# Hybrid decoder block: state-space, selected attention, memory attention and product-key experts

A Trainium2 kernel in Tile, and a series of changes to it. Each change is traced through the code, then its result is given.

The kernel runs one block over 512 tokens: input projections on TE in split float32r (high and low parts, three passes), then attention per head with masks from an indexer, a chunked state-space scan, attention over a memory, and a layer of product-key experts. In the scan, `prep` builds a decay matrix `E` for each of four groups and four chunks of 128 tokens, and `finish` multiplies it with the inputs into PSUM. For the experts, the weights of the first 384 tokens are spread into a dense table by one-hot matmuls and stored in `wd`, while the last 128 tokens gather their rows by index. Work tiles come from pools whose tags rotate through a fixed number of slots. Semaphores generated from each tile's reads and writes order the engines, and pools opened and closed in stages share the SBUF.

## The inputs

The reference program's inputs, by name, type and shape:

~~~text
x: float32 [1, 512, 1024]
mem: float32 [1, 256, 1024]
positions: int32 [1, 512]
norm_mix_g: float32 [1, 1024]
w_in: float32 [1, 1024, 9060]
conv_w: float32 [1, 4, 1, 3072]
conv_b: float32 [1, 3072]
dt_bias: float32 [1, 32]
a_log: float32 [1, 32]
d_skip: float32 [1, 32]
ssd_norm_g: float32 [1, 2048]
w_attn_branch: float32 [1, 1024, 1024]
w_ssd_branch: float32 [1, 2048, 1024]
w_out: float32 [1, 1024, 1024]
norm_cross_g: float32 [1, 1024]
norm_mem_g: float32 [1, 1024]
w_cross_q: float32 [1, 1024, 1024]
w_cross_kv: float32 [1, 1024, 2048]
w_cross_out: float32 [1, 1024, 1024]
norm_ffn_g: float32 [1, 1024]
w_peer_q: float32 [1, 1024, 2048]
peer_sub_keys: float32 [1, 8, 2, 128, 128]
peer_u: float32 [1, 16384, 1024]
peer_v: float32 [1, 16384, 1024]
norm_final_g: float32 [1024]
~~~

## The kernel

This version passes the check below. Parts that the changes do not touch are left out, as marked.

~~~python
import math
from contextlib import ExitStack
import numpy as np
import concourse.bass as bass
import concourse.tile as tile
from concourse import mybir
from concourse._compat import with_exitstack
F32 = mybir.dt.float32
R = mybir.dt.float32r
F16 = mybir.dt.float16
BF = mybir.dt.bfloat16
I32 = mybir.dt.int32
U32 = mybir.dt.uint32
AF = mybir.ActivationFunctionType
OP = mybir.AluOpType
AX = mybir.AxisListType
PSUM = bass.MemoryType.PSUM
DRAM = bass.MemoryType.DRAM
T = 512
D = 1024
KC = 8
NEG = -1.0e38
TAKEN = -3.0e38
LIMIT = -2.0e38
EPS = 1e-6
PC = {}
# ... lines 27 to 31 left out
NPRM = _at
CC = {}
# ... lines 34 to 38 left out
NCST = _at
CH_IQ, CH_MISC, CH_K, CH_V, CH_XBC, CH_Q, CH_Z, CH_G = 0, 2, 3, 5, 7, 31, 39, 55
N_CH = 71
N_KEPT = 64
DENSE = 384
NTB = DENSE // 128
TG = 16
A8 = 8
P1G, P2G = 2, 0
NEARLY = 2
DELAY = 3
@with_exitstack
def tile_hybrid(ctx, tc, xT, memT, pos, prm, cst, win, wab, wsb, wou, wcq, wckv, wco, wpq, subk, uT, utab, vtab,
                gffn, gfin, out):
    nc = tc.nc
    V, S, G, TE, SY = nc.vector, nc.scalar, nc.gpsimd, nc.tensor, nc.sync
    const = ctx.enter_context(tc.tile_pool(name="const", bufs=1))
    dram = ctx.enter_context(tc.tile_pool(name="dram", bufs=1, space=DRAM))
    cs = const.tile([128, NCST], F32, name="cs")
    pr = const.tile([128, NPRM], F32, name="pr")
    ones = const.tile([128, 128], F32, name="ones")
    onet = const.tile([128, 1], F32, name="onet")
    zero4 = const.tile([128, 4], F32, name="zero4")
    def cc(n, w=None):
        return cs[:, CC[n]:CC[n] + (w or 128)]
    def pc(n, j=0):
        return pr[:, PC[n] + j:PC[n] + j + 1]
# ... lines 66 to 68 left out
    def split(hi, lo, src, lo_eng=None):
        S.copy(hi, src)
        return (lo_eng or V).tensor_tensor(lo, src, hi.bitcast(F32), op=OP.subtract)
    def rsqrt_small(pool, ss, n, scale):
        v = pool.tile([128, 4], F32, name="rq_v", tag="rq_v", bufs=2)[:, :n]
        yi = pool.tile([128, 4], I32, name="rq_i", tag="rq_i", bufs=2)[:, :n]
        q = pool.tile([128, 4], F32, name="rq_q", tag="rq_q", bufs=2)[:, :n]
        V.tensor_scalar(v, ss, scale, EPS, op0=OP.mult, op1=OP.add)
        V.tensor_scalar(yi, v.bitcast(I32), -0.5, 1597463007.0, op0=OP.mult, op1=OP.add)
        y = yi.bitcast(F32)
        for _ in range(3):
            V.tensor_tensor(q, y, y, op=OP.mult)
            V.scalar_tensor_tensor(q, q, -0.5, v, op0=OP.mult, op1=OP.mult)
            V.scalar_tensor_tensor(y, q, 1.5, y, op0=OP.add, op1=OP.mult)
        return y
# ... lines 84 to 88 left out
    wp = pre.enter_context(tc.tile_pool(name="wp", bufs=2))
    sl = pre.enter_context(tc.tile_pool(name="sl", bufs=6))
    pp = pre.enter_context(tc.tile_pool(name="pp", bufs=3, space=PSUM))
    def slot(name, dt=F32):
        return sl.tile([128, KC, T], dt, name=name, tag="slot")
    def psum(tag="mm", name=None):
        return pp.tile([128, 512], F32, name=name or tag, tag=tag, bufs={"mm": 3, "sm": 3, "ac": 2}[tag])
    def wtile(src, eng=None):
        raw = wp.tile([128, KC, 128], F32, name="wr", tag="wr", bufs=3)
        SY.dma_start(raw, src)
        hi = wp.tile([128, KC, 128], R, name="wh", tag="wh")
        lo = wp.tile([128, KC, 128], R, name="wl", tag="wl")
        split(hi, lo, raw, eng or G)
        return hi, lo
    def mm3(ps, w, xh, xl, n=T, m=128, first=True, last=True, late_xl=False):
        hi, lo = w
        a, b, c = (hi, xh), (hi, xl), (lo, xh)
        order = [(*p, k) for k in range(KC) for p in (a, b)] + [(*c, k) for k in range(KC)]
        if late_xl:
            order = [(*p, k) for p in (a, c, b) for k in range(KC)]
        for i, (w_, x_, k) in enumerate(order):
            TE.matmul(ps[:m, :n], w_[:, k, :m], x_[:, k, :n], start=first and i == 0,
                      stop=last and i == len(order) - 1)
    def square(src, n, eng=None):
        sq = gen("sq")[:, :n]
        if eng is None:
            S.activation(sq, src, AF.Square)
        else:
            eng.tensor_tensor(sq, src, src, op=OP.mult)
        return sq
    def sum_small(ps, sq, n, first=True, last=True):
        nb = n // 128
        if first:
            TE.matmul(ps[:, :nb], ones, zero4[:, :nb], start=True, stop=False)
        for b in range(nb):
            TE.matmul(ps[:, b:b + 1], sq[:, b * 128:(b + 1) * 128], ones[:, 0:1], start=False,
                      stop=last and b == nb - 1)
    def add_square(acc, src, n, first):
        if first:
            S.activation(acc, src, AF.Square)
        else:
            V.tensor_tensor(acc, acc, square(src, n), op=OP.add)
    def rsqrt_bc(ss, n, width):
        return bcast(rsqrt_small(const, ss[:, :n // 128], n // 128, 1.0 / width), n)
    def bcast(y, n):
        pb = psum("sm", "ps_rs")
        for b in range(n // 128):
            TE.matmul(pb[:, b * 128:(b + 1) * 128], y[:, b:b + 1].to_broadcast([128, 128]), ident,
                      start=True, stop=True)
        return pb[:, :n]
    def norm_chunk(k, src, gname, H, L, n, rs):
        t = gen("nt")[:, :n]
        V.scalar_tensor_tensor(t, src, pc(gname, k), rs, op0=OP.mult, op1=OP.mult)
        split(H[:, k, :n], L[:, k, :n], t)
    atx = ExitStack()
    at = atx.enter_context(tc.tile_pool(name="at", bufs=1))
    wkA = ExitStack()
    wk = wkA.enter_context(tc.tile_pool(name="wk", bufs=2))
    GEN = {"gen": 11}
    def gen(name, dt=F32, p=128):
        tag = name if name in GEN else "gen"
        return wk.tile([p, T], dt, name=name, tag=tag, bufs=GEN[tag])
    x_sb = slot("x_sb")
# ... lines 152 to 154 left out
    for k in range(KC):
        SY.dma_start(x_sb[:, k, :], xT[:, k, :])
        x_k = x_sb[:, k, :]
        if k == 1:
            early.append(wtile(win[0], V))
        S.activation(gH[:, k, :], x_k, AF.Copy, scale=pc("g_mix", k))
        V.scalar_tensor_tensor(gL[:, k, :], x_k, pc("g_mix", k), gH[:, k, :].bitcast(F32),
                               op0=OP.mult, op1=OP.subtract)
        if k == 0:
            ssx = gen("ssx")
# ... lines 165 to 167 left out
        if k == 5:
            SY.dma_start(cs, cst)
            posi = gen("posi", I32)
            SY.dma_start(posi, bass.AP(tensor=pos.tensor, offset=pos.offset, ap=[[0, 128], [1, T]]))
    ss = psum("ac", "ss")
    early += [wtile(win[1]), wtile(win[2])]
    posf = gen("posf")
    V.tensor_copy(posf, posi)
    trig = {}
    def tables(j, nm):
# ... lines 178 to 186 left out
        for c in (c1, c2, c3):
            V.scalar_tensor_tensor(ang, kk, -c, ang, op0=OP.mult, op1=OP.add)
        V.tensor_scalar(ang, ang, -3.1415925, 3.1415925, op0=OP.max, op1=OP.min)
        sn = wk.tile([128, T], F32, name=f"sin_{nm}", bufs=1)
        co = wk.tile([128, T], F32, name=f"cos_{nm}", bufs=1)
        S.activation(sn, ang, AF.Sin)
        S.activation(co, ang, AF.Sin, scale=0.5)
        V.tensor_tensor(co, co, co, op=OP.mult)
        V.tensor_scalar(co, co, -2.0, 1.0, op0=OP.mult, op1=OP.add)
        trig[nm] = (co, sn)
    iq = [wk.tile([128, T], F32, name=f"iq{c}", bufs=1) for c in range(2)]
    kT = [wk.tile([128, T], F32, name=f"kT{c}", bufs=1) for c in range(2)]
    raw = []
    for c in range(4):
        if c == 3:
            early.append(wtile(win[CH_K]))
        raw.append(psum("mm", "ps_in"))
        mm3(raw[c], early[c], gH, gL)
        if c == 0:
# ... lines 206 to 223 left out
    def proj(ch, m=128):
        ps = psum("mm", "ps_in")
        mm3(ps, wtile(win[ch]), aH, aL, m=m)
        return ps
    def rope(ps, dst, kind, p=128):
        co, sn = trig[kind]
        if ps is not None:
            S.copy(dst[:p], ps[:p])
        t = gen("rp_t")
        blocks = [(0, 64)] if kind == "q" else [(o, o + 64) for o in range(0, p, 64)]
        for o, _ in blocks:
            V.tensor_tensor(t[o:o + 32], dst[o + 32:o + 64], sn[o + 32:o + 64], op=OP.mult)
            V.tensor_tensor(t[o + 32:o + 64], dst[o:o + 32], sn[o:o + 32], op=OP.mult)
        e = blocks[-1][1]
        V.tensor_tensor(dst[:e], dst[:e], co[:e], op=OP.mult)
        V.tensor_tensor(dst[:e], dst[:e], t[:e], op=OP.add)
    ik = wk.tile([128, T], F32, name="ik", bufs=1)
# ... lines 241 to 249 left out
    iw = wk.tile([128, 4, 4], F32, name="iw", bufs=1)
    vt = wk.tile([128, 4, 256], F32, name="vt", bufs=1)
    masks = [None] + [wk.tile([128, (b + 1) * 128], BF, name=f"mask{b}", bufs=1) for b in range(1, 4)]
    def choose():
# ... lines 254 to 257 left out
        for b in range(1, 4):
            n = (b + 1) * 128
            sc = wk.tile([128, T], F32, name="sc", tag="sc", bufs=2)
            for h in range(4):
                p0 = 64 * (h % 2)
                ps = psum("sm", "ps_ix")
                TE.matmul(ps[:, :n], iq[h // 2][p0:p0 + 64, b * 128:(b + 1) * 128], ik[p0:p0 + 64, :n],
                          start=True, stop=True)
                rl = gen("rl")
                S.activation(rl[:, :n], ps[:, :n], AF.Relu)
# ... lines 268 to 274 left out
            m8 = wk.tile([128, 16, 8], F32, name="m8", tag="m8", bufs=2)
# ... lines 276 to 280 left out
    def steps():
        ST = at.tile([64, T], F32, name="ST")
        ab = gen("ab", p=32)
        S.activation(ab, dx, AF.Abs)
        S.activation(ab, ab, AF.Exp, scale=-1.0)
        S.activation(ab, ab, AF.Ln, bias=onet[:32])
        V.scalar_tensor_tensor(ST[0:32], dx, 0.0, ab, op0=OP.max, op1=OP.add)
        na = at.tile([32, 1], F32, name="na")
        S.activation(na, pr[:32, PC["a_log"]:PC["a_log"] + 1], AF.Exp)
        V.tensor_scalar(na, na, -1.0, None, op0=OP.mult)
        V.tensor_scalar(ST[32:64], ST[0:32], na, None, op0=OP.mult)
        yield
        ps_dt = psum("sm", "ps_dt")
        for c in range(4):
            TE.transpose(ps_dt[:, c * 64:(c + 1) * 64], ST[:, c * 128:(c + 1) * 128], ident[:64, :64])
        dtm = at.tile([128, 4, 64], F32, name="dtm")
        V.tensor_copy(dtm.rearrange("p a b -> p (a b)"), ps_dt[:, :256])
        adt = at.tile([128, 128], F32, name="adt")
        V.tensor_copy(adt.rearrange("p (a b) -> p a b", a=4), dtm[:, :, 32:64])
        yield
        ps_a = psum("sm", "ps_a")
        TE.matmul(ps_a[:, :128], tri, adt, start=True, stop=True)
        acs = at.tile([128, 4, 32], F32, name="acs")
        V.tensor_copy(acs.rearrange("p a b -> p (a b)"), ps_a[:, :128])
        one1 = at.tile([128, 128], F32, name="one1")
        V.memset(one1, 1.0)
        ps_t = psum("sm", "ps_t")
        TE.matmul(ps_t[:, :128], one1, adt, start=True, stop=True)
        dte = at.tile([128, 4, 32], F32, name="dte")
        cdec = at.tile([128, 4, 32], F32, name="cdec")
        V.tensor_tensor(dte, ps_t[:, :128].rearrange("p (a b) -> p a b", a=4), acs, op=OP.subtract)
        S.activation(dte, dte, AF.Exp)
        S.activation(cdec.rearrange("p a b -> p (a b)"), ps_t[:, :128], AF.Exp)
        yield
        ps_at = psum("sm", "ps_at")
        for c in range(4):
            TE.transpose(ps_at[:32, c * 128:(c + 1) * 128], acs[:, c, :], ident)
        acT = gen("acT", p=32)
        V.tensor_copy(acT, ps_at[:32])
        acd = dram.tile([32, T], F32, name="acd")
        SY.dma_start(acd, acT)
        made.append((dtm, acs, dte, cdec, acd))
        yield
    made = []
    stepper = steps()
    chooser = choose()
    def choose_some(n):
        for _ in range(n):
            next(chooser, None)
    for c in range(2):
        if c == 0:
            rope(None, kT[0], "q")
        else:
            rope(proj(CH_K + c), kT[c], "q")
    for c in range(2):
        ps = proj(CH_V + c)
# ... lines 337 to 339 left out
        for b in range(4):
            TE.transpose(ps2[:, b * 128:(b + 1) * 128], vT[:, b * 128:(b + 1) * 128], ident)
        S.copy(vt[:, :, c * 128:(c + 1) * 128], ps2.rearrange("p (a b) -> p a b", a=4))
    xs = [slot("xs0"), slot("xs1")]
    def xchunk(j):
        return xs[j // 8][:, j % 8, :]
    bT = [at.tile([128, T], F32, name=f"bT{g}") for g in range(4)]
    cT = [at.tile([128, T], F32, name=f"cT{g}") for g in range(4)]
    def conv(j, dst):
        ps = proj(CH_XBC + j)
        t = gen("cv")
        cw = PC["conv_w"] + 4 * j
        S.activation(t, ps, AF.Identity, bias=pc("conv_b", j), scale=pr[:, cw + 3:cw + 4])
        for k in range(1, 4):
            V.scalar_tensor_tensor(t[:, k:], ps[:, :T - k], pr[:, cw + 3 - k:cw + 4 - k], t[:, k:],
                                   op0=OP.mult, op1=OP.add)
        S.activation(dst, t, AF.Silu)
        if j:
            choose_some(3)
    zd = dram.tile([16, 128, T], F32, name="zd")
    gad = dram.tile([16, 128, T], F32, name="gad")
    def spill(ch, dst, func):
        ps = proj(ch)
        t = gen("spill")
        S.activation(t, ps, func, scale=0.5 if func == AF.Tanh else 1.0)
        S.dma_start(dst, t)
    for g in range(4):
        for j in range(4):
            conv(4 * g + j, xchunk(4 * g + j))
            spill(CH_Z + 4 * g + j, zd[4 * g + j], AF.Silu)
            if 4 * g + j:
                next(stepper, None)
        conv(16 + g, bT[g])
        conv(20 + g, cT[g])
    choose_some(100)
    dtm, acs, dte, cdec, acd = made[0]
    oH, oL = slot("oH", R), slot("oL", R)
    for h in range(8):
        kv = h // 4
        qT = gen("qT")
        rope(proj(CH_Q + h), qT, "q")
        po = psum("ac", "po")
        for b in range(4):
            n = (b + 1) * 128
            ps = psum("sm", "ps_l")
            TE.matmul(ps[:, :n], qT[:, b * 128:(b + 1) * 128], kT[kv][:, :n], start=True, stop=True)
            lg = gen("lg")
            st = wk.tile([128, 4], F32, name="st", tag="st", bufs=8)
            V.tensor_tensor_reduce(lg[:, :n], ps[:, :n], masks[b] if b else cneg, 1.0, -3.0e38, OP.add, OP.max,
                                   accum_out=st[:, 0:1])
            sc_ = 128 ** -0.5
            V.tensor_scalar(st[:, 1:2], st[:, 0:1], -sc_, None, op0=OP.mult)
            S.activation(lg[:, :n], lg[:, :n], AF.Exp, bias=st[:, 1:2], scale=sc_, accum_out=st[:, 2:3])
            V.reciprocal(st[:, 3:4], st[:, 2:3])
            V.tensor_scalar(lg[:, :n], lg[:, :n], st[:, 3:4], None, op0=OP.mult)
            pt_ps = psum("sm", "pt_ps")
            for s in range(b + 1):
                TE.transpose(pt_ps[:, s * 128:(s + 1) * 128], lg[:, s * 128:(s + 1) * 128], ident)
            pt = gen("pt")
            S.copy(pt[:, :n], pt_ps[:, :n])
            for s in range(b + 1):
                TE.matmul(po[:, b * 128:(b + 1) * 128], vt[:, s, kv * 128:(kv + 1) * 128],
                          pt[:, s * 128:(s + 1) * 128], start=s == 0, stop=s == b)
        split(oH[:, h, :], oL[:, h, :], po)
        spill(CH_G + h, gad[h], AF.Tanh)
    wkA.close()
    wkB = ExitStack()
    wk = wkB.enter_context(tc.tile_pool(name="wkb", bufs=2, reuse_waits="tile"))
    GEN.update(gen=3, z=2, th=1)
    def prep(g, c):
        cols = slice(c * 128, (c + 1) * 128)
        acb = wk.tile([128, 8, 128], F32, name="acb", tag="acb")
        SY.dma_start(acb, bass.AP(tensor=acd.tensor, offset=acd.offset + g * 8 * T + c * 128,
                                  ap=[[0, 128], [T, 8], [1, 128]]))
        ea = None
        if c > 0:
            ea = wk.tile([128, 4, 128], F32, name="ea", tag="ea")
            for u in range(2):
                SY.dma_start(ea[64 * u:64 * u + 64],
                             bass.AP(tensor=acd.tensor, offset=acd.offset + (g * 8 + u) * T + c * 128,
                                     ap=[[0, 64], [2 * T, 4], [1, 128]]))
        pcb = psum("sm", "pcb")
        TE.matmul(pcb[:, :128], bT[g][:, cols], cT[g][:, cols], start=True, stop=True)
        if c < 3:
            TE.transpose(pcb[:, 128:256], bT[g][:, cols], ident)
        px = psum("sm", "px")
        for j in range(4):
            TE.transpose(px[:, j * 128:(j + 1) * 128], xchunk(4 * g + j)[:, cols], ident)
        E = wk.tile([128, 8, 128], F32, name="E", tag="E")
        for h in range(8):
            V.tensor_scalar(E[:, h, :], acb[:, h, :], acs[:, c, g * 8 + h:g * 8 + h + 1], 0.0,
                            op0=OP.subtract, op1=OP.min)
        cbm = wk.tile([128, 128], F32, name="cbm", tag="cbm")
        V.tensor_tensor(cbm, pcb[:, :128], tri, op=OP.mult)
        S.activation(E, E, AF.Exp)
        xdt = wk.tile([128, 8, 64], F32, name="xdt", tag="xdt")
        V.tensor_tensor(xdt, px.rearrange("p (h d) -> p h d", h=8),
                        dtm[:, c, g * 8:g * 8 + 8, None].to_broadcast([128, 8, 64]), op=OP.mult)
        if c > 0:
            S.activation(ea, ea, AF.Exp)
        bt = xde = None
        if c < 3:
            bt = wk.tile([128, 128], F32, name="bt", tag="bt")
            S.copy(bt, pcb[:, 128:256])
            xde = wk.tile([128, 8, 64], F32, name="xde", tag="xde")
            G.tensor_tensor(xde, xdt, dte[:, c, g * 8:g * 8 + 8, None].to_broadcast([128, 8, 64]), op=OP.mult)
        G.tensor_tensor(E[:, :5], E[:, :5], cbm[:, None, :].to_broadcast([128, 5, 128]), op=OP.mult)
        V.tensor_tensor(E[:, 5:], E[:, 5:], cbm[:, None, :].to_broadcast([128, 3, 128]), op=OP.mult)
        return E, xdt, ea, bt, xde
    def finish(g, c, made, state):
        E, xdt, ea, bt, xde = made
        cols = slice(c * 128, (c + 1) * 128)
        yt = wk.tile([128, 4, 128], F32, name="yt", tag="yt")
        if c > 0:
            pf = psum("sm", "pf")
            for j in range(4):
                TE.matmul(pf[:, j * 128:(j + 1) * 128], state[:, j * 128:(j + 1) * 128], cT[g][:, cols],
                          start=True, stop=True)
            V.tensor_tensor(yt, pf.rearrange("p (a b) -> p a b", a=4), ea, op=OP.mult)
        ns = None
        if c < 3:
            pst = psum("ac", "pst")
            TE.matmul(pst, bt, xde.rearrange("p h d -> p (h d)"), start=True, stop=True)
            ns = wk.tile([128, 512], F32, name="state", tag="state")
            if c == 0:
                S.copy(ns, pst)
            else:
                V.tensor_tensor(ns.rearrange("p (h d) -> p h d", h=8), state.rearrange("p (h d) -> p h d", h=8),
                                cdec[:, c, g * 8:g * 8 + 8, None].to_broadcast([128, 8, 64]), op=OP.mult)
                V.tensor_tensor(ns, ns, pst, op=OP.add)
        py = psum("ac", "py")
        for j in range(4):
            for u in range(2):
                TE.matmul(py[64 * u:64 * u + 64, j * 128:(j + 1) * 128], xdt[:, 2 * j + u, :],
                          E[:, 2 * j + u, :], start=True, stop=True)
        if c > 0:
            V.tensor_tensor(yt, yt, py.rearrange("p (a b) -> p a b", a=4), op=OP.add)
        else:
            S.copy(yt, py.rearrange("p (a b) -> p a b", a=4))
        for j in range(4):
            xc = xchunk(4 * g + j)[:, cols]
            V.scalar_tensor_tensor(xc, xc, pc("d_skip", 4 * g + j), yt[:, j, :], op0=OP.mult, op1=OP.add)
        return ns
    ssy = const.tile([128, T], F32, name="ssy", tag="rsf")
    def ygate(m):
        z = gen("z")
        SY.dma_start(z, zd[m])
        y = xchunk(m)
        (V if m >= 12 else G).tensor_tensor(y, y, z, op=OP.mult)
        add_square(ssy, y, T, m == 0)
    def attn_out(m):
        th = gen("th")
        SY.dma_start(th, gad[m])
        psa = psum("mm", "psa")
        mm3(psa, wtile(wab[m]), oH, oL)
        V.scalar_tensor_tensor(t1[:, m, :], th, 1.0, psa, op0=OP.add, op1=OP.mult)
    def mem_chunk(k):
        me = wk.tile([128, 256], F32, name="me", tag="me", bufs=2)
        SY.dma_start(me, memT[:, k, :])
        return me
    todo = [(g, c) for g in range(4) for c in range(4)]
    made = prep(0, 0)
    state = None
    for i, (g, c) in enumerate(todo):
# ... lines 504 to 506 left out
        else:
            if i == 8:
# ... lines 509 to 511 left out
                ssm = at.tile([128, 256], F32, name="ssm")
# ... lines 513 to 516 left out
            if i == 12:
                ps = psum("sm", "ss_m")
                sum_small(ps, ssm, 256)
                rsm = at.tile([128, 256], F32, name="rsm")
# ... lines 521 to 534 left out
    tp = right.enter_context(tc.tile_pool(name="tp", bufs=1, side="right", reuse_waits="tile"))
    s2 = pre.enter_context(tc.tile_pool(name="s2", bufs=2, reuse_waits="tile"))
    def slot2(name, dt=F32):
        return s2.tile([128, KC, T], dt, name=name, tag="slot2")
    wkC = ExitStack()
    wk = wkC.enter_context(tc.tile_pool(name="wkc", bufs=2, reuse_waits="tile"))
# ... lines 541 to 544 left out
    def ysplit(m):
        y = xchunk(m)
        hi, lo = yH[m // 8][:, m % 8, :], yL[m // 8][:, m % 8, :]
        S.activation(hi, y, AF.Copy, scale=pc("g_ssd", m))
        V.scalar_tensor_tensor(lo, y, pc("g_ssd", m), hi.bitcast(F32), op0=OP.mult, op1=OP.subtract)
# ... lines 550 to 552 left out
    def mem_kv(m):
        ps = psum("mm", "ps_kv")
        mm3(ps, wtile(wckv[m]), meH, meL, n=256)
        if m < 8:
            S.copy(kkT[:, m, :], ps[:, :256])
        else:
            vT = gen("vvT")[:, :256]
            S.copy(vT, ps[:, :256])
            ps2 = psum("sm", "ps_vv")
            for i in range(2):
                TE.transpose(ps2[:, i * 128:(i + 1) * 128], vT[:, i * 128:(i + 1) * 128], ident)
            V.tensor_copy(kkv[:, m - 8, 256:512], ps2[:, :256])
    split_order = [8, 9, 10, 11, 0, 1, 2, 3, 4, 5, 6, 7, 12, 13, 14, 15]
    for m in range(12):
# ... lines 567 to 572 left out
        if m == 10:
            rsy = const.tile([128, T], F32, name="rsy", tag="rsf")
# ... lines 575 to 587 left out
    h1 = tp.tile([128, KC, T], F32, name="h1")
    ss = psum("ac", "ss")
    sh = const.tile([128, T], F32, name="sh1", tag="rsf")
# ... lines 591 to 605 left out
    rs = wk.tile([128, T], F32, name="rs_c", bufs=1)
# ... lines 607 to 610 left out
    for h in range(4):
        qc = wk.tile([128, 2, T], F32, name="qc", tag="qc", bufs=2)
# ... lines 613 to 616 left out
        pt = wk.tile([128, 2, T], F32, name="ptc", tag="ptc", bufs=1)
        for b in range(4):
# ... lines 619 to 622 left out
            st = wk.tile([128, 4], F32, name="stc", tag="stc", bufs=8)
# ... lines 624 to 635 left out
        for i in range(2):
            ps = psum("sm", "ps_co")
            for mc in range(2):
                TE.matmul(ps, kkv[:, 2 * h + i, 256 + mc * 128:384 + mc * 128], pt[:, mc, :],
                          start=mc == 0, stop=mc == 1)
            split(xH[:, 2 * h + i, :], xL[:, 2 * h + i, :], ps)
    ss = psum("ac", "ss")
    sh = const.tile([128, T], F32, name="sh2", tag="rsf")
    for m in range(8):
# ... lines 645 to 649 left out
        else:
            sum_small(ss, sh, T, True, False)
            sum_small(ss, square(h1[:, m, :], T), T, False, True)
    y = rsqrt_small(const, ss[:, :4], 4, 1.0 / D)
    wkC.close()
    pre.close()
    pw = ctx.enter_context(tc.tile_pool(name="pw", bufs=1, reuse_waits="tile"))
    fH = pw.tile([128, KC, T], R, name="fH")
    fL = pw.tile([128, KC, T], R, name="fL")
    htm = pw.tile([128, 4, D], F32, name="htm")
    afg = pw.tile([128, D], F32, name="afg")
    acc = pw.tile([128, D], F32, name="acc")
    gidx = pw.tile([128, 128], I32, name="gidx")
    gwt = pw.tile([128, 128], F32, name="gwt")
    gdot = pw.tile([128, 128], F32, name="gdot")
    up = ctx.enter_context(tc.tile_pool(name="up", bufs=2, reuse_waits="tile"))
    gp = ctx.enter_context(tc.tile_pool(name="gp", bufs=7, reuse_waits="tile"))
    wd = dram.tile([DENSE // TG, 128, 128 * TG], F32, name="wd")
    gd = dram.tile([N_KEPT, 128, DENSE], F32, name="gd")
    pq = ctx.enter_context(tc.tile_pool(name="pq", bufs=3, space=PSUM, reuse_waits="tile"))
    def psum(tag="mm", name=None):
        return pq.tile([128, 512], F32, name=name or tag, tag=tag, bufs={"mm": 2, "sm": 6}[tag])
    se2 = ExitStack()
    sq = se2.enter_context(tc.tile_pool(name="sq", bufs=2, reuse_waits="tile"))
    slA, slB, slW = (sq.tile([128, 4, 128], F32, name=n, bufs=1) for n in ("slA", "slB", "slW"))
# ... lines 675 to 681 left out
    for k in range(KC):
        t = gp.tile([128, D], F32, name="ft", tag="gr")[:, :T]
        V.scalar_tensor_tensor(t, h1[:, k, :], pc("g_ffn", k), rsf, op0=OP.mult, op1=OP.mult)
        split(fH[:, k, :], fL[:, k, :], t, G if k % 2 else V)
    gb = gp.tile([128, D], F32, name="gb", tag="gr")
# ... lines 687 to 690 left out
    sp = se1.enter_context(tc.tile_pool(name="sp", bufs=2, side="right", reuse_waits="tile"))
    sk = sp.tile([128, 16, 128], F32, name="sk", bufs=1)
    SY.dma_start(sk, subk)
    io16 = sp.tile([128, 16], F16, name="io16", bufs=1)
    V.tensor_copy(io16, cc("iota")[:, 0:16])
    io2 = sq.tile([128, 128, 2], F16, name="io2", bufs=1)
    V.tensor_copy(io2, cc("iota")[:, :, None].to_broadcast([128, 128, 2]))
    lo_eng = [G]
    kept = [0]
    def wtile(src, tag):
        raw = up.tile([128, KC, 128], F32, name=tag + "r", tag=tag + "r")
        load = SY.dma_start(raw, src)
        if kept[0] < N_KEPT:
            last_load[0] = load
        hi = up.tile([128, KC, 128], R, name=tag + "h", tag=tag + "h")
        lo = up.tile([128, KC, 128], R, name=tag + "l", tag=tag + "l")
        lo_ = split(hi, lo, raw, lo_eng[0])
        if lo_eng[0] is G:
            last_lo[0] = lo_
        return hi, lo
    KEEP = [(a % A8) < 4 for a in range(128)]
    kept_at = [a for a in range(128) if KEEP[a]]
    last_lo, last_ml, last_load = [None], [None], [None]
    def layer1(a):
        hi, lo = wtile(uT[a], "u")
        ps = psum("mm", "ps_u")
        mm3(ps, (hi, lo), fH, fL, n=DENSE)
        g = up.tile([128, DENSE], F32, name="ga", tag="ga")
        S.activation(g, ps[:, :DENSE], AF.Gelu)
        return g
    def keep_some(n):
        for _ in range(n):
            if kept[0] < N_KEPT:
                S.dma_start(gd[kept[0]], layer1(kept_at[kept[0]]))
                kept[0] += 1
    def gather_u(k):
        r = gp.tile([128, D], F32, name="gr", tag="gr")
        G.indirect_dma_start(out=r[:], out_offset=None, in_=utab[:, :],
                             in_offset=bass.IndirectOffsetOnAxis(ap=gidx[:, k:k + 1], axis=0))
        return lambda: V.scalar_tensor_tensor(r, r, 1.0, afg, op0=OP.mult, op1=OP.mult,
                                              accum_out=gdot[:, k:k + 1])
    def gather_act(h):
        hs = slice(h * 16, (h + 1) * 16)
        S.activation(gdot[:, hs], gdot[:, hs], AF.Gelu)
        V.tensor_tensor(gwt[:, hs], gwt[:, hs], gdot[:, hs], op=OP.mult)
    def gather_v(k):
        r = gp.tile([128, D], F32, name="gr", tag="gr")
        G.indirect_dma_start(out=r[:], out_offset=None, in_=vtab[:, :],
                             in_offset=bass.IndirectOffsetOnAxis(ap=gidx[:, k:k + 1], axis=0))
        if k == 0:
            return lambda: V.tensor_scalar(acc, r, gwt[:, 0:1], None, op0=OP.mult)
        return lambda: V.scalar_tensor_tensor(acc, r, gwt[:, k:k + 1], acc, op0=OP.mult, op1=OP.add)
    gq = []
    for h in range(8):
        for k in range(16):
            gq.append((gather_u, h * 16 + k, h))
        for k in range(16):
            gq.append((gather_v, h * 16 + k, h))
    gq = gq[::-1]
    due = [[] for _ in range(DELAY)]
# ... lines 751 to 766 left out
    for h in range(8):
        sS = sp.tile([128, 2, 4, 128], F32, name="sS", tag="sS")
        for p in range(2):
            ps = psum("mm", "ps_q")
            mm3(ps, wtile(wpq[2 * h + p], "u"), fH, fL, late_xl=h + p == 0)
            qy = sp.tile([128, T], F32, name="qy", tag="qy")
# ... lines 773 to 778 left out
        tv = sp.tile([128, 4, 2, 16], F32, name="tv", tag="tv")
        ti = sp.tile([128, 4, 2, 16], U32, name="ti", tag="ti")
        cv = sp.tile([128, 4, 16], F32, name="cv", tag="cv")
        ci = sp.tile([128, 4, 16], U32, name="ci", tag="ci")
# ... lines 783 to 792 left out
        ca = sp.tile([128, 4, 64], F32, name="ca", tag="ca")
# ... lines 794 to 804 left out
        ij = sp.tile([128, 2, 4, 16], F32, name="ij", tag="ij")
        fi, fj = ij[:, 0], ij[:, 1]
        sh = sp.tile([128, 2, 4, 16], U32, name="sh", tag="sh")
        u = sp.tile([128, 4, 16], F32, name="u", tag="u")
# ... lines 809 to 812 left out
        V.tensor_scalar(fi, u, -1.0, 0.0, op0=OP.add, op1=OP.max)
        V.scalar_tensor_tensor(u, fi, 1.0, fi, op0=OP.min, op1=OP.add)
        V.tensor_scalar(fj, fi, 4.0, 24.0, op0=OP.mult, op1=OP.add)
        V.scalar_tensor_tensor(u, u, 8.0, fj, op0=OP.mult, op1=OP.min)
        V.scalar_tensor_tensor(u, fi, 48.0, u, op0=OP.add, op1=OP.min)
        V.tensor_tensor(fj, ci, u, op=OP.subtract)
        tf = sp.tile([128, 4, 2, 16], F16, name="tf", tag="tf")
        V.tensor_copy(tf, ti)
        oh = sp.tile([128, 2, 4, 16, 16], F16, name="oh", tag="oh")
        ohf = oh.rearrange("p a b s j -> p (a b s) j")
        S.copy(ohf, ij.rearrange("p a b s -> p (a b s)")[:, :, None].to_broadcast([128, 128, 16]))
        V.tensor_tensor(ohf, ohf, io16[:, None, :].to_broadcast([128, 128, 16]), op=OP.is_equal)
        for p, sl_ in ((0, slA), (1, slB)):
            o = oh[:, p]
            V.tensor_tensor(o, o, tf[:, :, p, None, :].to_broadcast([128, 4, 16, 16]), op=OP.mult)
            for w in (8, 4, 2):
                V.tensor_tensor(o[:, :, :, 0:w], o[:, :, :, 0:w], o[:, :, :, w:2 * w], op=OP.add)
            V.tensor_tensor(sl_[:, :, h * 16:(h + 1) * 16], o[:, :, :, 0], o[:, :, :, 1], op=OP.add)
        ex = sp.tile([128, 4, 16], F32, name="ex", tag="ex")
        V.tensor_tensor(ex, cv, cv[:, :, 0:1].to_broadcast([128, 4, 16]), op=OP.subtract)
        S.activation(ex, ex, AF.Exp)
        sm = sp.tile([128, 4], F32, name="sm_", tag="sm_")
        V.tensor_reduce(sm, ex, axis=AX.X, op=OP.add)
        V.reciprocal(sm, sm)
        V.tensor_tensor(slW[:, :, h * 16:(h + 1) * 16], ex, sm[:, :, None].to_broadcast([128, 4, 16]), op=OP.mult)
        hs = slice(h * 16, (h + 1) * 16)
        V.scalar_tensor_tensor(gidx[:, hs], slA[:, 3, hs], 128.0, slB[:, 3, hs], op0=OP.mult, op1=OP.add)
        V.tensor_copy(gwt[:, hs], slW[:, 3, hs])
    se1.close()
    vp = ctx.enter_context(tc.tile_pool(name="vp", bufs=1, side="right", reuse_waits="tile"))
    def turned(b):
        eT = []
        for i, sl_ in enumerate((slA, slB, slW)):
            ps = psum("sm", "ps_e")
            TE.transpose(ps[:, :128], sl_[:, b, :], ident)
            if i < 2:
                e = sq.tile([128, 128], F16, name=f"e{i}", tag=f"e{i}")
                V.tensor_copy(e, ps[:, :128])
                eT.append(e)
            else:
                wf = sq.tile([128, 128], F32, name="wf", tag="wf")
                V.tensor_scalar(wf, ps[:, :128], 32768.0, None, op0=OP.mult)
                wh = sq.tile([128, 128], F16, name="whh", tag="whh")
                wl = sq.tile([128, 128], F16, name="wll", tag="wll")
                V.tensor_copy(wh, wf)
                V.tensor_tensor(wl, wf, wh, op=OP.subtract)
                eT += [wh, wl]
        return eT
    nxt = turned(0)
    for b in range(NTB):
        eT = nxt
        for g in range(128 // TG):
            if g == 5 and b + 1 < NTB:
                nxt = turned(b + 1)
            stg = sq.tile([128, 128, TG], F32, name="stg", tag="stg")
            for u in range(TG // 8):
                t0 = g * TG + u * 8
                def bc(i):
                    return eT[i][:, t0:t0 + 8].rearrange("p (q i) -> p q i", i=2)[:, :, None, :].to_broadcast(
                        [128, 4, 128, 2])
                io = io2[:, None, :, :].to_broadcast([128, 4, 128, 2])
                oa = sq.tile([128, 4, 128, 2], F16, name="oa", tag="oa", bufs=3)
                ob = sq.tile([128, 4, 128, 2], F16, name="ob", tag="ob")
                obh = sq.tile([128, 4, 128, 2], F16, name="obh", tag="obh", bufs=3)
                obl = sq.tile([128, 4, 128, 2], F16, name="obl", tag="obl", bufs=3)
                V.tensor_tensor(oa, io, bc(0), op=OP.is_equal)
                V.tensor_tensor(ob, io, bc(1), op=OP.is_equal)
                V.tensor_tensor(obh, ob, bc(2), op=OP.mult)
                V.tensor_tensor(obl, ob, bc(3), op=OP.mult)
                for q in range(2):
                    ps = psum("sm", "ps_w")
                    for i in range(4):
                        w_ps, at_ = ps[:, i * 128:(i + 1) * 128], (slice(None), (q * 4 + i) // 2, slice(None), i % 2)
                        TE.matmul(w_ps, obh[at_], oa[at_], start=True, stop=False)
                        TE.matmul(w_ps, obl[at_], oa[at_], start=False, stop=True)
                    S.activation(stg[:, :, u * 8 + q * 4:u * 8 + q * 4 + 4].rearrange("b a t -> b t a"),
                                 ps.rearrange("b (t a) -> b t a", t=4), AF.Copy, scale=1.0 / 32768)
            S.dma_start(wd[b * (128 // TG) + g], stg.rearrange("b a t -> b (a t)"))
            keep_some(2 if b * 8 + g < NEARLY else 1)
# ... lines 892 to 894 left out
    mp = ctx.enter_context(tc.tile_pool(name="mp", bufs=2, reuse_waits="tile"))
    yo = [[psum("sm", f"yo{b}{i}") for i in range(2)] for b in range(NTB)]
    def layer2(a, g, W8):
        raw = vp.tile([128, D], F32, name="vr", tag="vr", bufs=3)
        with tc.issue_after(last_load[0].ins):
            SY.dma_start(raw, vtab[a * 128:(a + 1) * 128, :])
        vh = vp.tile([128, D], R, name="vh", tag="vh", bufs=3)
        vl = vp.tile([128, D], R, name="vl", tag="vl", bufs=3)
        last_lo[0] = split(vh, vl, raw, G)
        ai = a % A8
        mf = mp.tile([128, DENSE], F32, name="mf", tag="mf", bufs=3)
        V.tensor_tensor(mf.rearrange("p (g t) -> p g t", t=TG), g.rearrange("p (g t) -> p g t", t=TG),
                        W8[:, :, ai * TG:(ai + 1) * TG], op=OP.mult)
        mh = mp.tile([128, DENSE], R, name="mh", tag="mh", bufs=3)
        ml = mp.tile([128, DENSE], R, name="ml", tag="ml", bufs=3)
        last_ml[0] = split(mh, ml, mf)
        return mh, ml, vh, vl
    def sum_up(a, parts, blocks):
        mh, ml, vh, vl = parts
        passes = ((mh, vh), (ml, vh), (mh, vl))
        for p, (m, v) in enumerate(passes):
            for b in blocks:
                for i in range(2):
                    TE.matmul(yo[b][i], m[:, b * 128:(b + 1) * 128], v[:, i * 512:(i + 1) * 512],
                              start=a == seq[0] and p == 0, stop=a == seq[-1] and p == 2)
    def load_w(j):
        W8 = mp.tile([128, DENSE // TG, A8 * TG], F32, name="W8", tag="W8")
        SY.dma_start(W8, bass.AP(tensor=wd.tensor, offset=wd.offset + j * A8 * TG,
                                 ap=[[128 * TG, 128], [128 * 128 * TG, DENSE // TG], [1, A8 * TG]]))
        n = sum(KEEP[j * A8:(j + 1) * A8])
        gk = mp.tile([128, 4, DENSE], F32, name="gk", tag="gk")
        SY.dma_start(gk[:, :n], bass.AP(tensor=gd.tensor, offset=gd.offset + sum(KEEP[:j * A8]) * 128 * DENSE,
                                        ap=[[DENSE, 128], [128 * DENSE, n], [1, DENSE]]))
        return W8, gk
    gf = mp.tile([128, D], F32, name="gf", bufs=1)
    SY.dma_start(gf, gfin)
    def block_out(b, parts):
        st = mp.tile([128, 2], F32, name="stf", tag="stf")
        j = gp.tile([128, D], F32, name="gj", tag="gr")
        for i in range(2):
            hb = htm[:, b, i * 512:(i + 1) * 512]
            V.tensor_tensor(hb, hb, parts[i], op=OP.add)
            S.activation(j[:, i * 512:(i + 1) * 512], hb, AF.Square, accum_out=st[:, i:i + 1])
        V.tensor_tensor(st[:, 0:1], st[:, 0:1], st[:, 1:2], op=OP.add)
        y = rsqrt_small(const, st[:, 0:1], 1, 1.0 / D)
        if b < NTB - 1:
            hb = htm[:, b, :]
            G.tensor_tensor(hb, hb, gf, op=OP.mult)
            S.activation(hb, hb, AF.Copy, scale=y)
            SY.dma_start(out[b * 128:(b + 1) * 128, :], hb)
            return
# ... lines 946 to 1007 left out
def _wt(w):
    k, m = w.shape
    return w.reshape(k // 128, 128, m // 128, 128).transpose(2, 1, 0, 3)
def kernel(**inputs):
# ... lines 1012 to 1018 left out
    def heads(i, d):
        h = d // 8
        at = list(range(0, h)) + list(range(2 * h, 32 + h)) + list(range(h, 2 * h)) + list(range(32 + h, d))
        p = part(i)
        return p.reshape(D, -1, d)[:, :, at].reshape(p.shape)
# ... lines 1024 to 1026 left out
    def put(name, a):
        a = np.asarray(a)
        prm[:a.shape[0], PC[name]:PC[name] + a.shape[1]] = a
# ... lines 1030 to 1064 left out
    for n, a in arrays.items():
        a = np.ascontiguousarray(a)
        feed[n] = a
        args.append(nc.dram_tensor(n, a.shape, mybir.dt.from_np(a.dtype), kind="ExternalInput").ap())
    args.append(nc.dram_tensor("out", (T, D), F32, kind="ExternalOutput").ap())
# ... lines 1070 to 1074 left out
~~~

## The check

Each version is built for the chip and then run in the instruction-level simulator with its race detector on. The run must end, and the outputs must be finite and agree with the reference within bounds. A version can fail by a data race (a PSUM bank conflict among them), a semaphore race, a deadlock, NaN or inf, wrong values, a read of memory that it has not written, or a refusal by the build. The simulator fills memory that was never written with NaN and refuses most reads of bytes that still belong to an earlier tile. Tile gives a tile its slot at its first write; tiles of one tag take their slots in the order in which the code first writes them, while other ready work may be reordered; a deadlock over slots is found when the kernel is built.

## Change 1, to the kernel above

~~~diff
--- before.py
+++ after.py
@@ -693,8 +693,8 @@
     SY.dma_start(sk, subk)
     io16 = sp.tile([128, 16], F16, name="io16", bufs=1)
     V.tensor_copy(io16, cc("iota")[:, 0:16])
-    io2 = sq.tile([128, 128, 2], F16, name="io2", bufs=1)
-    V.tensor_copy(io2, cc("iota")[:, :, None].to_broadcast([128, 128, 2]))
+    io8 = sq.tile([128, 128, 8], F16, name="io8", bufs=1)
+    V.tensor_copy(io8, cc("iota")[:, :, None].to_broadcast([128, 128, 8]))
     lo_eng = [G]
     kept = [0]
     def wtile(src, tag):
@@ -868,23 +868,21 @@
             for u in range(TG // 8):
                 t0 = g * TG + u * 8
                 def bc(i):
-                    return eT[i][:, t0:t0 + 8].rearrange("p (q i) -> p q i", i=2)[:, :, None, :].to_broadcast(
-                        [128, 4, 128, 2])
-                io = io2[:, None, :, :].to_broadcast([128, 4, 128, 2])
-                oa = sq.tile([128, 4, 128, 2], F16, name="oa", tag="oa", bufs=3)
-                ob = sq.tile([128, 4, 128, 2], F16, name="ob", tag="ob")
-                obh = sq.tile([128, 4, 128, 2], F16, name="obh", tag="obh", bufs=3)
-                obl = sq.tile([128, 4, 128, 2], F16, name="obl", tag="obl", bufs=3)
-                V.tensor_tensor(oa, io, bc(0), op=OP.is_equal)
-                V.tensor_tensor(ob, io, bc(1), op=OP.is_equal)
+                    return eT[i][:, None, t0:t0 + 8].to_broadcast([128, 128, 8])
+                oa = sq.tile([128, 128, 8], F16, name="oa", tag="oa", bufs=3)
+                ob = sq.tile([128, 128, 8], F16, name="ob", tag="ob")
+                obh = sq.tile([128, 128, 8], F16, name="obh", tag="obh", bufs=3)
+                obl = sq.tile([128, 128, 8], F16, name="obl", tag="obl", bufs=3)
+                V.tensor_tensor(oa, io8, bc(0), op=OP.is_equal)
+                V.tensor_tensor(ob, io8, bc(1), op=OP.is_equal)
                 V.tensor_tensor(obh, ob, bc(2), op=OP.mult)
                 V.tensor_tensor(obl, ob, bc(3), op=OP.mult)
                 for q in range(2):
                     ps = psum("sm", "ps_w")
                     for i in range(4):
-                        w_ps, at_ = ps[:, i * 128:(i + 1) * 128], (slice(None), (q * 4 + i) // 2, slice(None), i % 2)
-                        TE.matmul(w_ps, obh[at_], oa[at_], start=True, stop=False)
-                        TE.matmul(w_ps, obl[at_], oa[at_], start=False, stop=True)
+                        t = q * 4 + i
+                        TE.matmul(ps[:, i * 128:(i + 1) * 128], obh[:, :, t], oa[:, :, t], start=True, stop=False)
+                        TE.matmul(ps[:, i * 128:(i + 1) * 128], obl[:, :, t], oa[:, :, t], start=False, stop=True)
                     S.activation(stg[:, :, u * 8 + q * 4:u * 8 + q * 4 + 4].rearrange("b a t -> b t a"),
                                  ps.rearrange("b (t a) -> b t a", t=4), AF.Copy, scale=1.0 / 32768)
             S.dma_start(wd[b * (128 // TG) + g], stg.rearrange("b a t -> b (a t)"))
~~~

The change replaces io2 with a wider io8, lays oa, ob, obh and obl out as [128, 128, 8] with the token innermost, and has the matmuls read them as strided slices [:, :, t]. Two things are to be checked: whether obh[:, :, t], obl[:, :, t] and oa[:, :, t] hold the one-hots of token t0 + t for its column of ps, and whether sq with io8 fits in SBUF beside the open pools.

`io8[p, a, t]` holds the value of `iota` at a in all eight inner places, and `bc(i)` broadcasts `eT[i][:, None, t0:t0 + 8]` over a. So `oa[p, a, t]` is 1 exactly where a equals slot p's index for token t0 + t, and `ob`, `obh` and `obl` share that indexing. Each matmul pair takes `t = q * 4 + i` and writes column block i of `ps`. `S.activation` copies that block to place `u * 8 + q * 4 + i` of `stg`, which is token t0 + t. The one-hots match their columns.

`io8` takes 2 KiB per partition against 0.5 for `io2`, while `oa`, `ob`, `obh` and `obl` stay at 2 KiB a buffer. `sq` is then 49 KiB. With `pw` 57.5, `up` 27, `gp` 28 and the printed tiles of `sp` at 36.6, that is 198.1 KiB. On the side of `sp`, `tp` before it (16 in printed tiles) and `vp` after it (36) are smaller. The Trainium skill's page "SBUF — State Buffer" gives about 208 usable. In the version it starts from, `sl` 96, `wp` 28, `at` 23.5 and `wk` 51.6 fit beside the same `const`, so `const` is at most 8.9 KiB. The sum is at most 207, and the pool fits.

Verdict: it passes the check.

Result: the version passed the check.

## Change 2, on top of change 1

~~~diff
--- before.py
+++ after.py
@@ -443,8 +443,7 @@
             S.copy(bt, pcb[:, 128:256])
             xde = wk.tile([128, 8, 64], F32, name="xde", tag="xde")
             G.tensor_tensor(xde, xdt, dte[:, c, g * 8:g * 8 + 8, None].to_broadcast([128, 8, 64]), op=OP.mult)
-        G.tensor_tensor(E[:, :5], E[:, :5], cbm[:, None, :].to_broadcast([128, 5, 128]), op=OP.mult)
-        V.tensor_tensor(E[:, 5:], E[:, 5:], cbm[:, None, :].to_broadcast([128, 3, 128]), op=OP.mult)
+        V.tensor_tensor(E, E, cbm[:, None, :].to_broadcast([128, 8, 128]), op=OP.mult)
         return E, xdt, ea, bt, xde
     def finish(g, c, made, state):
         E, xdt, ea, bt, xde = made
~~~

In prep, the product of E and cbm, formerly divided between G for the first five heads and V for the last three, becomes one V.tensor_tensor over all eight. Two things are to be checked: whether the broadcast of cbm multiplies each entry of E exactly once after the Exp, and whether every entry of E is finite where tri makes cbm zero.

Eight `V.tensor_scalar` instructions fill `E[:, h, :]`, one per head, and `S.activation(E, E, AF.Exp)` rewrites the whole tile in place. The new instruction reads and writes all of `E`, 8 heads by 128 columns, or 1,024 entries per partition. `cbm[:, None, :]` has one plane of 128 columns, repeated for each head. The two lines it replaces covered heads 0 to 4 and heads 5 to 7, which are the same eight. V's read of `E` depends on the write by S, so it waits for the Exp, and the matmuls into `py` depend on V's write. Each entry is multiplied once, after the Exp.

The argument of the Exp is the result of `op0=OP.subtract, op1=OP.min` against 0.0, so it is never above 0. Where `tri` is zero, the column's token precedes the row's, `acb` is at least `acs`, and the clamp leaves 0. Exp gives about 1 there, and that times the zero in `cbm` is 0. Elsewhere Exp lies between 0 and about 1. Every factor is finite, so no NaN enters `py`.

Verdict: it passes the check.

Result: the version passed the check.

## Change 3, on top of change 2

~~~diff
--- before.py
+++ after.py
@@ -144,7 +144,7 @@
     at = atx.enter_context(tc.tile_pool(name="at", bufs=1))
     wkA = ExitStack()
     wk = wkA.enter_context(tc.tile_pool(name="wk", bufs=2))
-    GEN = {"gen": 11}
+    GEN = {"gen": 12}
     def gen(name, dt=F32, p=128):
         tag = name if name in GEN else "gen"
         return wk.tile([p, T], dt, name=name, tag=tag, bufs=GEN[tag])
@@ -302,6 +302,8 @@
         TE.matmul(ps_a[:, :128], tri, adt, start=True, stop=True)
         acs = at.tile([128, 4, 32], F32, name="acs")
         V.tensor_copy(acs.rearrange("p a b -> p (a b)"), ps_a[:, :128])
+        nacs = at.tile([128, 4, 32], F32, name="nacs")
+        V.tensor_scalar(nacs.rearrange("p a b -> p (a b)"), ps_a[:, :128], -1.0, None, op0=OP.mult)
         one1 = at.tile([128, 128], F32, name="one1")
         V.memset(one1, 1.0)
         ps_t = psum("sm", "ps_t")
@@ -319,7 +321,7 @@
         V.tensor_copy(acT, ps_at[:32])
         acd = dram.tile([32, T], F32, name="acd")
         SY.dma_start(acd, acT)
-        made.append((dtm, acs, dte, cdec, acd))
+        made.append((dtm, acs, nacs, dte, cdec, acd))
         yield
     made = []
     stepper = steps()
@@ -372,36 +374,53 @@
         conv(16 + g, bT[g])
         conv(20 + g, cT[g])
     choose_some(100)
-    dtm, acs, dte, cdec, acd = made[0]
+    dtm, acs, nacs, dte, cdec, acd = made[0]
     oH, oL = slot("oH", R), slot("oL", R)
-    for h in range(8):
-        kv = h // 4
+    att_scale = 128 ** -0.5
+    def q_head(h):
         qT = gen("qT")
         rope(proj(CH_Q + h), qT, "q")
-        po = psum("ac", "po")
+        return qT
+    def scores(h, qT):
+        rows = []
         for b in range(4):
             n = (b + 1) * 128
             ps = psum("sm", "ps_l")
-            TE.matmul(ps[:, :n], qT[:, b * 128:(b + 1) * 128], kT[kv][:, :n], start=True, stop=True)
+            TE.matmul(ps[:, :n], qT[:, b * 128:(b + 1) * 128], kT[h // 4][:, :n], start=True, stop=True)
             lg = gen("lg")
             st = wk.tile([128, 4], F32, name="st", tag="st", bufs=8)
             V.tensor_tensor_reduce(lg[:, :n], ps[:, :n], masks[b] if b else cneg, 1.0, -3.0e38, OP.add, OP.max,
                                    accum_out=st[:, 0:1])
-            sc_ = 128 ** -0.5
-            V.tensor_scalar(st[:, 1:2], st[:, 0:1], -sc_, None, op0=OP.mult)
-            S.activation(lg[:, :n], lg[:, :n], AF.Exp, bias=st[:, 1:2], scale=sc_, accum_out=st[:, 2:3])
+            V.tensor_scalar(st[:, 1:2], st[:, 0:1], -att_scale, None, op0=OP.mult)
+            S.activation(lg[:, :n], lg[:, :n], AF.Exp, bias=st[:, 1:2], scale=att_scale, accum_out=st[:, 2:3])
+            rows.append((n, lg, st))
+        for n, lg, st in rows:
             V.reciprocal(st[:, 3:4], st[:, 2:3])
             V.tensor_scalar(lg[:, :n], lg[:, :n], st[:, 3:4], None, op0=OP.mult)
+        return rows
+    def turn(rows):
+        pts = []
+        for n, lg, _ in rows:
             pt_ps = psum("sm", "pt_ps")
-            for s in range(b + 1):
+            for s in range(n // 128):
                 TE.transpose(pt_ps[:, s * 128:(s + 1) * 128], lg[:, s * 128:(s + 1) * 128], ident)
             pt = gen("pt")
             S.copy(pt[:, :n], pt_ps[:, :n])
+            pts.append(pt)
+        return pts
+    qT = q_head(0)
+    for h in range(8):
+        rows = scores(h, qT)
+        if h < 7:
+            qT = q_head(h + 1)
+        pts = turn(rows)
+        spill(CH_G + h, gad[h], AF.Tanh)
+        po = psum("ac", "po")
+        for b, pt in enumerate(pts):
             for s in range(b + 1):
-                TE.matmul(po[:, b * 128:(b + 1) * 128], vt[:, s, kv * 128:(kv + 1) * 128],
+                TE.matmul(po[:, b * 128:(b + 1) * 128], vt[:, s, (h // 4) * 128:(h // 4 + 1) * 128],
                           pt[:, s * 128:(s + 1) * 128], start=s == 0, stop=s == b)
         split(oH[:, h, :], oL[:, h, :], po)
-        spill(CH_G + h, gad[h], AF.Tanh)
     wkA.close()
     wkB = ExitStack()
     wk = wkB.enter_context(tc.tile_pool(name="wkb", bufs=2, reuse_waits="tile"))
@@ -427,11 +446,9 @@
             TE.transpose(px[:, j * 128:(j + 1) * 128], xchunk(4 * g + j)[:, cols], ident)
         E = wk.tile([128, 8, 128], F32, name="E", tag="E")
         for h in range(8):
-            V.tensor_scalar(E[:, h, :], acb[:, h, :], acs[:, c, g * 8 + h:g * 8 + h + 1], 0.0,
-                            op0=OP.subtract, op1=OP.min)
+            S.activation(E[:, h, :], acb[:, h, :], AF.Exp, bias=nacs[:, c, g * 8 + h:g * 8 + h + 1])
         cbm = wk.tile([128, 128], F32, name="cbm", tag="cbm")
         V.tensor_tensor(cbm, pcb[:, :128], tri, op=OP.mult)
-        S.activation(E, E, AF.Exp)
         xdt = wk.tile([128, 8, 64], F32, name="xdt", tag="xdt")
         V.tensor_tensor(xdt, px.rearrange("p (h d) -> p h d", h=8),
                         dtm[:, c, g * 8:g * 8 + 8, None].to_broadcast([128, 8, 64]), op=OP.mult)
~~~

The change regroups attention into q_head, scores and turn with twelve gen buffers, and computes E by one Exp per head directly from acb with bias nacs. Two things are to be checked: whether each gen tile gets a slot without waiting on a tile whose last reader comes later in the code, and whether every entry of E is finite when multiplied by cbm, including where tri is zero.

Four `lg` tiles, the next `qT` and `rp_t` are the most `gen` tiles that await a later reader before `turn`. Each `pt` is first written after the last transpose of its `lg`, and `spill` meets four `pt` and one `qT`. Six of twelve slots are thus held at most, and no first write waits on later code.

`ST[32:64]` is a softplus times `na`, which is minus Exp of `a_log`, so no entry of `adt` is positive. The matmul with `tri` sums them over a chunk, so `acs` falls from token to token. Where `tri` is zero, the column's token precedes the row's, and acb + nacs is the positive sum of up to 127 negated `adt` values. FP32 Exp overflows above about 88.7, a mean of 0.70 per token. Softplus of 0 alone is 0.69, and each head scales it by Exp of `a_log`.

The clamp against 0.0 is gone, so the `S.activation` that reads `acb[:, h, :]` writes inf into `E` for such entries. The zero in `cbm` comes afterwards, and inf times 0 is NaN rather than a masked entry.

Verdict: it produces NaN or inf.

Result: the version produced NaN or inf.

~~~text
NonfiniteError: dt.float32@acb_3356_set:[[1024, 128], [1, 128]]_acted has 121 nonfinite elements, 0.738525390625%
~~~
